# A change to a kernel

A Trainium2 kernel in raw Bass for eight cores. Each change is traced through the code before it is run; then its result is given, and at the end why.

## The inputs

From the reference program:

~~~python
D_MODEL = 1024
BATCH = 8
SEQ = 4096
DEPTH = 1
HEAD_DIM = 128
HEADS_PER_GROUP = 4
DILATED_GROUPS = ((128, 1), (512, 4), (2048, 16))
N_GROUPS = 3
N_ATTN_HEADS = N_GROUPS * HEADS_PER_GROUP
ATTN_WIDTH = N_ATTN_HEADS * HEAD_DIM
ATTN_OUT_WIDTH = HEADS_PER_GROUP * HEAD_DIM
BLOCK = 128
CONV_WIDTH = D_MODEL
CONV_K = 3
D_FF = 4 * D_MODEL
N_MOD = 6
IN_COLS = 3 * ATTN_WIDTH + 3 * CONV_WIDTH + 2 * D_MODEL
EPS = 1e-6
NEG_INF = -1e30
kernel_name = "hybrid_dilated_attn_shortconv_gated_block"
def setup_inputs(seed: int = 0) -> dict:
    key = jax.random.key(seed)
    ks = jax.random.split(key, 16)
    f32 = jnp.float32
    nrm = lambda k, shape, s: jax.random.normal(k, shape, f32) * s
    return {
        "x": jax.random.normal(ks[0], (BATCH, SEQ, D_MODEL), f32),
        "c": jax.random.normal(ks[1], (BATCH, D_MODEL), f32),
        "w_ada": nrm(ks[2], (DEPTH, D_MODEL, N_MOD * D_MODEL), D_MODEL ** -0.5),
        "b_ada": nrm(ks[3], (DEPTH, N_MOD * D_MODEL), 0.01),
        "g_norm_mix": 1.0 + nrm(ks[4], (DEPTH, D_MODEL), 0.02),
        "w_in": nrm(ks[5], (DEPTH, D_MODEL, IN_COLS), D_MODEL ** -0.5),
        "b_gate": nrm(ks[6], (DEPTH, 2 * D_MODEL), 0.01),
        "conv_w": nrm(ks[7], (DEPTH, CONV_K, CONV_WIDTH), CONV_K ** -0.5),
        "w_branch_attn": nrm(ks[8], (DEPTH, ATTN_OUT_WIDTH, D_MODEL), ATTN_OUT_WIDTH ** -0.5),
        "w_branch_conv": nrm(ks[9], (DEPTH, CONV_WIDTH, D_MODEL), CONV_WIDTH ** -0.5),
        "w_out": nrm(ks[10], (DEPTH, D_MODEL, D_MODEL), D_MODEL ** -0.5),
        "g_norm_mlp": 1.0 + nrm(ks[11], (DEPTH, D_MODEL), 0.02),
        "w_mlp_in": nrm(ks[12], (DEPTH, D_MODEL, D_FF), D_MODEL ** -0.5),
        "w_mlp_out": nrm(ks[13], (DEPTH, D_FF, D_MODEL), D_FF ** -0.5),
        "g_norm_final": 1.0 + nrm(ks[14], (D_MODEL,), 0.02),
    }
~~~

## The kernel

This version passes the check below. Parts that the changes do not touch are left out, as marked.

~~~python
import numpy as np
import concourse.bass as bass
import concourse.mybir as mybir
from concourse.alu_op_type import AluOpType as ALU
from concourse.bass_utils import run_bass_kernel_spmd
F32 = mybir.dt.float32
BF16 = mybir.dt.bfloat16
AF = mybir.ActivationFunctionType
D = 1024
S = 4096
NT = S // 128
KC = D // 128
DFF = 4096
IN_COLS = 9728
EPS = 1e-6
DIL = (1, 4, 16)
N_HEADS = 12
HEADS = [(j, g) for j in range(4) for g in range(3)]
NEG = -30000.0
ROWB = 415 * 512
LEAD = 18
PAIRS = ((0, 2), (2, 1), (3, 2), (5, 1), (6, 2), (8, 2), (10, 2), (12, 2), (14, 2))
class Kernel:
    def __init__(self):
        nc = self.nc = bass.Bass('TRN2', target_bir_lowering=False)
        self.big = nc.alloc_sbuf_tensor('big', [128, ROWB // 4], F32)
        self.ps = [nc.alloc_psum_tensor('ps%d' % b, [128, 512], F32) for b in range(8)]
        self.full = [nc.alloc_semaphore('bank%d_full' % b) for b in range(8)]
        self.free = [nc.alloc_semaphore('bank%d_free' % b) for b in range(8)]
        self.count = [0] * 8
        self.slot = {}
        self.turn = 0
        self.names = {}
        self.dram()
        self.sbuf()
    def sem(self, name):
        if name not in self.names:
            self.names[name] = self.nc.alloc_semaphore(name)
        return self.names[name]
    def dram(self):
        nc = self.nc
        io = self.io = {}
        for name, shape in (('x', [S, D]), ('ccol', [128, 8]), ('w_ada', [12, 128, 8, 512]), ('cols', [128, 48]),
# ... lines 44 to 47 left out
            io[name] = nc.dram_tensor(name, list(shape), F32, kind='ExternalInput').ap()
        io['out'] = nc.dram_tensor('out', [S, D], F32, kind='ExternalOutput').ap()
        for name, shape, dt in (('x1s', [S, D], F32), ('gbd', [2, 128, D], F32), ('fd', [16, 128, 32, 256], BF16),
                                ('hTd', [8, 128, 8, 512], BF16), ('h2d', [8, 128, 8, 512], BF16),
                                ('vd', [N_HEADS, 128, 32, 128], BF16), ('od', [4, 128, S], BF16)):
            io[name] = nc.dram_tensor(name, list(shape), dt, kind='Internal').ap()
    def f32(self, kb, n, parts=128):
        o = int(kb * 1024)
        assert o % 64 == 0 and o + 4 * n <= ROWB, (kb, n)
        return self.big[0:parts, o // 4: o // 4 + n]
    def bf16(self, kb, n):
        o = int(kb * 1024)
        assert o % 64 == 0 and o + 2 * n <= ROWB, (kb, n)
        return self.big[:, o // 4: o // 4 + n // 2].bitcast(BF16)
    def psf(self, b):
        return self.ps[b][:, :]
    def psb(self, b):
        return self.ps[b][:, :].bitcast(BF16)
    def sbuf(self):
        f32, bf16 = self.f32, self.bf16
        self.idb = bf16(207, 128)
        self.modc = f32(207.25, 32)
        self.onesb = bf16(0.25, 128)
        self.ones32 = f32(0.5, 128)
        self.bgate = f32(1.125, 16)
# ... lines 73 to 80 left out
        self.fx = [f32(68 + 4 * i, D) for i in range(4)]
        self.fxn = [bf16(84 + 2 * i, D) for i in range(4)]
        self.fjunk = bf16(92, D)
        self.id32 = f32(94, 128)
        self.wst = [f32(k, 8 * 512).rearrange('p (k n) -> p k n', k=8) for k in (100, 116, 180, 140)]
        self.acca = [[f32(k + 2 * e, 512) for e in range(2)] for k in (132, 136, 196, 200)]
        self.wv = [bf16(156 + 8 * i, 8 * 512).rearrange('p (k n) -> p k n', k=8) for i in range(3)]
        self.vst = [bf16(100 + 4 * i, 4 * 4 * 128).rearrange('p (j b e) -> p j b e', j=4, b=4) for i in range(8)]
        self.oTs = bf16(68, S)
        self.acc = f32(100, 2 * S).rearrange('p (c t) -> p c t', c=2)
        self.qT = [bf16(132, S), bf16(156, S)]
        self.kT = [bf16(140, S), bf16(164, S)]
        self.vt = [bf16(k, S).rearrange('p (b e) -> p b e', b=32) for k in (148, 172)]
        self.wq = [bf16(180 + 4 * i, 8 * 256).rearrange('p (k m n) -> p k m n', k=8, m=2) for i in range(2)]
        self.PT = [bf16(188 + i, 512) for i in range(3)]
        self.bias4 = [f32(192 + 2 * i, 512) for i in range(2)]
        self.sbt = [f32(196 + 2 * i, 512) for i in range(3)]
        self.gst = [f32(68 + 2 * i, 512) for i in range(2)]
        self.brow = [f32(72 + 2 * i, 512, 1) for i in range(2)]
        self.adst = [f32(76 + 8 * i, 4 * 512).rearrange('p (k n) -> p k n', k=4) for i in range(2)]
        self.tmpb = [f32(k, 512) for k in (92, 202, 204)]
        self.accb = [f32(94 + 2 * i, 512) for i in range(3)]
        self.wc = [bf16(k, 3 * 8 * 512).rearrange('p (m k n) -> p m k n', m=3, k=8) for k in (76, 4)]
        self.wgt = [[bf16(k, n * 256).rearrange('p (k n) -> p k n', n=256) for k, n in parts]
                    for parts in (((36, 12), (42, 16)), ((132, 12), (138, 16)), ((50, 12), (146, 16)), ((100, 12), (106, 16)))]
        self.wo = bf16(114, 8 * D).rearrange('p (k n) -> p k n', k=8)
        self.hc = [bf16(k, 8 * 512).rearrange('p (k t) -> p k t', k=8) for k in (28, 156)]
        self.yT = bf16(180, 8 * 512).rearrange('p (k t) -> p k t', k=8)
        self.ccs = f32(56, 512)
        self.ub = [f32(58 + 2 * i, 512) for i in range(2)]
        self.z = f32(62, 514)
# ... lines 112 to 135 left out
    def take(self, E, key, b=None):
        if b is None:
            b = self.turn % 8
            self.turn += 1
        n = self.count[b]
        self.count[b] += 1
        self.slot[key] = (b, n)
        if n:
            E.wait_ge(self.free[b], n)
        return b
    def fill(self, E, key):
        b = (0, 1, 7)[self.turn % 3]
        self.turn += 1
        return self.take(E, key, b)
    def wait_full(self, E, key):
        b, n = self.slot[key]
        E.wait_ge(self.full[b], n + 1)
        return b
    def wait_free(self, E, key):
        b, n = self.slot[key]
        E.wait_ge(self.free[b], n + 1)
    def pe(self, E):
        sem, full, psf, psb = self.sem, self.full, self.psf, self.psb
# ... lines 159 to 191 left out
        for gp in range(192):
# ... lines 193 to 242 left out
    def v_units(self, c):
        if c == 8:
            return [(2, 1, r) for r in range(16)]
        units = [(0, 4 * c + i, 0) for i in range(4)] + [(1, c, r) for r in range(4)]
        if 3 <= c <= 6:
            units += [(2, 0, 4 * (c - 3) + i) for i in range(4)]
        return units
    def v_rows(self, g, n, r, k):
        d = DIL[g]
        h, st = divmod(n * 128 * d + r, 2048)
        return self.hT[:, h, k, st:st + 127 * d + 1:d]
    def h_chunk(self, c):
        return self.hT[:, c // 4, :, (c % 4) * 512:(c % 4) * 512 + 512]
    def v_group(self, c, u):
        return (0, 2, 4, 6, 9, 12, 15, 18, 20)[c] + u // 4
    def conv_units(self, gp):
        n, c = LEAD, gp - 192 + LEAD
        return range((c * 24 + n - 1) // n, ((c + 1) * 24 + n - 1) // n) if c >= 0 else ()
    def pe_ada(self, E, q):
        E.wait_ge(self.sem('adB'), 15 * q + 15)
        b = self.fill(E, ('ada', q))
        if q < 4:
            E.wait_ge(self.sem('brow%d' % (q % 2)), 16 * (q // 2 + 1))
            E.matmul(self.psf(b), lhsT=self.ones32, rhs=self.accb[q % 3], start=True, stop=False)
            mm = E.matmul(self.psf(b), lhsT=self.ones32[0:1, 0:128], rhs=self.brow[q % 2], start=False, stop=True)
        else:
            for i in range(4):
                mm = E.matmul(self.psf(b)[:, i:i + 1], lhsT=self.accb[q % 3][:, i * 128:(i + 1) * 128],
                              rhs=self.ones32[:, 0:1], start=True, stop=True)
        mm.then_inc(self.full[b], 1)
    def pe_proj(self, E, hi, n):
        tc, m = divmod(n, 2)
        w = self.wq[hi % 2]
        if n == 0:
            E.wait_ge(self.sem('wq%d' % (hi % 2)), 16 * (hi // 2 + 1))
        b = self.fill(E, ('qk', hi, n))
        for k in range(8):
            mm = E.matmul(self.psf(b), lhsT=w[:, k, m, :], rhs=self.h_chunk(tc)[:, k, :], start=k == 0, stop=k == 7)
        mm.then_inc(self.full[b], 1)
    def pair(self, gp):
        hi, pm = divmod(gp, 16)
        nb = (S // DIL[HEADS[hi][1]]) // 128
        return hi, 2 * pm, 1 if (2 * pm) % nb == 0 else 0
    def v_at(self, hi, qb):
        d = DIL[HEADS[hi][1]]
        r, n = divmod(qb, (S // d) // 128)
        return self.vt[hi % 2][:, n * d + r, :]
    def pe_scores(self, E, gp):
        hi, qb, s0 = self.pair(gp)
        qT, kT = self.qT[hi % 2], self.kT[hi % 2]
        if gp % 16 == 0:
# ... lines 294 to 296 left out
        sc = self.psf(b)
        if not s0:
            E.matmul(sc[:, 0:128], lhsT=kT[:, (qb - 1) * 128:qb * 128], rhs=qT[:, qb * 128:(qb + 1) * 128],
                     start=True, stop=True)
        E.matmul(sc[:, 128:384], lhsT=kT[:, qb * 128:(qb + 1) * 128], rhs=qT[:, qb * 128:(qb + 2) * 128],
                 start=True, stop=True)
        mm = E.matmul(sc[:, 384:512], lhsT=kT[:, (qb + 1) * 128:(qb + 2) * 128],
                      rhs=qT[:, (qb + 1) * 128:(qb + 2) * 128], start=True, stop=True)
        mm.then_inc(self.full[b], 1)
    def pe_pv(self, E, gp):
        hi, qb, s0 = self.pair(gp)
        if gp % 16 == 0:
            E.wait_ge(self.sem('vt%d' % (hi % 2)), 16 * (hi // 2 + 1))
        E.wait_ge(self.sem('pt'), gp + 1)
        b = self.take(E, ('pv', gp), 5 + gp % 2)
        pb = self.psf(b)
        pt = self.PT[gp % 3]
        pt4 = pt.rearrange('p (b t q) -> p b t q', b=2, t=2)
        E.matmul(pb[:, 0:256], lhsT=self.v_at(hi, qb), rhs=pt[:, 128:384], start=True, stop=False)
        if not s0:
            E.matmul(pb[:, 0:128], lhsT=self.v_at(hi, qb - 1), rhs=pt[:, 0:128], start=False, stop=False)
        E.matmul(pb[:, 128:256], lhsT=self.v_at(hi, qb + 1), rhs=pt[:, 384:512], start=False, stop=True)
        if not s0:
            E.matmul(pb[:, 256:512], lhsT=self.onesb, rhs=pt4[:, :, 0, :], start=True, stop=False)
            mm = E.matmul(pb[:, 256:512], lhsT=self.onesb, rhs=pt4[:, :, 1, :], start=False, stop=True)
        else:
            E.matmul(pb[:, 256:512], lhsT=self.onesb, rhs=pt4[:, :, 1, :], start=True, stop=False)
            mm = E.matmul(pb[:, 384:512], lhsT=self.onesb, rhs=pt[:, 256:384], start=False, stop=True)
        mm.then_inc(self.full[b], 1)
    def pe_conv(self, E, t, n, bank):
        c, m = divmod(n, 3)
        if m == 0 and c == 0:
            E.wait_ge(self.sem('hc%d' % (t % 2)), 16 * (t // 2 + 1))
        if t == 0 and m == 0 and c % 4 == 0:
            E.wait_ge(self.sem('wc%d' % (c // 4)), 16)
        b = bank(E, (('cc', 'cx', 'cb')[m], t, c))
        for k in range(8):
            mm = E.matmul(self.psf(b), lhsT=self.wc[c // 4][:, (1, 2, 0)[m], k, (c % 4) * 128:(c % 4) * 128 + 128],
                          rhs=self.hc[t % 2][:, k, :], start=k == 0, stop=k == 7)
        mm.then_inc(self.full[b], 1)
    def pe_gate(self, E, t, f):
        self.pe_sigmoids(E, t, f)
        self.pe_branches(E, t, f)
    def pe_sigmoids(self, E, t, f):
        (wb, wg), c = self.wgt[f // 2], slice(128 * (f % 2), 128 * (f % 2) + 128)
        h = self.hc[t % 2]
        if t == 0 and f % 2 == 0:
            E.wait_ge(self.sem('wg%d' % (f // 2)), 32)
        for m, name in ((0, 'ga'), (8, 'gb')):
            b = self.take(E, (name, t, f))
            for k in range(8):
                mm = E.matmul(self.psf(b), lhsT=wg[:, m + k, c], rhs=h[:, k, :], start=k == 0, stop=k == 7)
            mm.then_inc(self.full[b], 1)
# ... lines 350 to 363 left out
    def pe_out(self, E, t, i):
        if i == 0:
            E.wait_ge(self.sem('mrg'), 8 * (t + 1))
            if t == 0:
                E.wait_ge(self.sem('wo'), 16)
        for half in range(2):
            b = self.take(E, ('o', t, i, half))
            for f in range(8):
                mm = E.matmul(self.psf(b), lhsT=self.mrg[:, f, i * 128:(i + 1) * 128],
                              rhs=self.wo[:, f, half * 512:(half + 1) * 512], start=f == 0, stop=f == 7)
            mm.then_inc(self.full[b], 1)
    def pe_flip(self, E, t):
        E.wait_ge(self.sem('xn2'), 4 * (t + 1))
        for kp in range(4):
            b = self.take(E, ('h2', t, kp))
            for kk in range(2):
                for i in range(4):
                    c0 = kk * 512 + i * 128
                    k = kp * 2 + kk
                    mm = E.transpose(out=self.psb(b)[:, c0:c0 + 128], in_=self.xn[i][:, k * 128:(k + 1) * 128],
                                     identity=self.idb)
            mm.then_inc(self.full[b], 1)
# ... lines 386 to 390 left out
        for name, wi, hi, bank in (('P1', 0, 0, 'a'), ('P6', 4, 4, 'x'), ('P2', 1, 1, 'a'), ('P7', 5, 5, 'x'),
                                   ('P5', 3, 3, 'y'), ('P4', 2, 6, 'x'), ('P3', 6, 2, 'y')):
# ... lines 393 to 429 left out
    def act(self, E):
        sem, free = self.sem, self.free
        E.wait_ge(sem('small'), 80)
        E.activation(out=self.c_sig, in_=self.c_sb, func=AF.Sigmoid).then_inc(sem('csig'), 1)
# ... lines 434 to 449 left out
        for gp in range(192):
# ... lines 451 to 467 left out
            if g == 0 and (hi == 0 or pm >= 8):
                b = self.wait_full(E, ('pv', gp))
                if hi:
                    E.wait_ge(sem('oT'), 8 * j)
# ... lines 472 to 506 left out
    def act_norm(self, E, g):
        E.wait_ge(self.sem('xo_add'), 4 * g + 4)
        for r in range(2):
            q = 2 * g + r
            if q:
                E.wait_ge(self.sem('sq3'), q)
            E.activation(out=self.junk2, in_=self.xo[q % 4], func=AF.Square,
                         accum_out=self.stat[q][:, 0:1]).then_inc(self.sem('sq3'), 1)
        for r in range(2):
            q = 2 * g + r
            E.wait_ge(self.sem('var3'), q + 1)
            E.activation(out=self.stat[q][:, 4:5], in_=self.stat[q][:, 0:1], func=AF.Sqrt).then_inc(self.sem('sd3'), 1)
    def act_row(self, E, i):
        st = self.stat[i]
        E.wait_ge(self.sem('fx%d' % (i % 4)), 16 * (i // 4 + 1))
        E.activation(out=self.fjunk, in_=self.fx[i % 4], func=AF.Square, accum_out=st[:, 0:1]).then_inc(self.sem('sq'), 1)
        E.wait_ge(self.sem('var'), i + 1)
        E.activation(out=st[:, 2:3], in_=st[:, 1:2], func=AF.Sqrt).then_inc(self.sem('sd'), 1)
    def act_hT(self, E, c):
        if c == 0:
            E.wait_ge(self.sem('modc'), 2)
        for kp in range(2):
            b = self.wait_full(E, ('xT', c, kp))
            for kk in range(2):
                k = kp * 2 + kk
                op = E.activation(out=self.h_chunk(c)[:, k, :], in_=self.psb(b)[:, kk * 512:(kk + 1) * 512], func=AF.Identity,
                                  bias=self.modc[:, 8 + k:9 + k], scale=self.modc[:, k:k + 1])
            op.then_inc(self.free[b], 1)
    def act_v(self, E, c, u):
        gi = self.v_group(c, u)
        b = self.wait_full(E, ('v', c, u))
        if gi >= 8:
            E.wait_ge(self.sem('vst%d' % (gi % 8)), 16 * (gi // 8))
        E.activation(out=self.vst[gi % 8][:, :, u % 4, :], in_=self.psf(b).rearrange('p (j e) -> p j e', j=4),
                     func=AF.Copy).then_inc(self.free[b], 1)
    def act_bias(self, E, hi):
        j, g = HEADS[hi]
        if hi >= 2:
            self.wait_free(E, ('sc', (hi - 2) * 16 + 15))
        E.dma_start(out=self.bias4[hi % 2], in_=self.io['abias'][4 * g + j]).then_inc(self.sem('bias%d' % (hi % 2)), 16)
    def qk_view(self, hi, n):
        tc, m = divmod(n, 2)
        d = DIL[HEADS[hi][1]]
        dst = (self.qT, self.kT)[m][hi % 2].rearrange('p (r l) -> p r l', r=d)
        return dst[:, :, tc * (512 // d):(tc + 1) * (512 // d)]
    def act_proj(self, E, hi, n):
        b = self.wait_full(E, ('qk', hi, n))
        if n < 2 and hi == 1:
            self.wait_full(E, ('v', 8, 15))
        if n < 2 and hi >= 2:
            self.wait_full(E, ('sc', (hi - 2) * 16 + 15))
        E.activation(out=self.qk_view(hi, n), in_=self.psf(b).rearrange('p (m r) -> p r m', r=DIL[HEADS[hi][1]]),
                     func=AF.Copy, scale=float(128 ** -0.5) if n % 2 == 0 else 1.0).then_inc(self.free[b], 1)
    def act_exp(self, E, gp):
        hi, qb, s0 = self.pair(gp)
        v = slice(s0 * 128, 512)
        if gp >= 3:
            self.wait_full(E, ('pv', gp - 3))
        self.wait_free(E, ('sc', gp))
        E.activation(out=self.PT[gp % 3][:, v], in_=self.sbt[gp % 3][:, v], func=AF.Exp).then_inc(self.sem('pt'), 1)
    def act_ada(self, E, q):
        b = self.wait_full(E, ('ada', q))
        if q >= 2:
            E.wait_ge(self.sem('gst%d' % (q % 2)), 16)
        E.activation(out=self.gst[q % 2], in_=self.psf(b), func=AF.Copy).then_inc(self.free[b], 1)
    def act_den(self, E, j, s):
        if s == 0:
            self.wait_free(E, ('pv', 48 * j + 46))
            self.wait_free(E, ('pv', 48 * j + 47))
        den = self.acc[:, 1, s * 512:(s + 1) * 512]
        E.activation(out=den, in_=den, func=AF.Ln).then_inc(self.sem('ln'), 1)
        E.wait_ge(self.sem('ln'), 8 * j + s + 1)
        E.activation(out=den, in_=den, func=AF.Exp, scale=-1.0).then_inc(self.sem('rden'), 1)
    def act_conv(self, E, t, n):
# ... lines 581 to 587 left out
        else:
            self.wait_free(E, ('cx',) + divmod(v - 1, 8))
        if t >= 2 and c == 0:
            E.wait_ge(self.sem('h2d'), 16 * (t - 1))
        E.activation(out=self.ccs, in_=self.psf(b), func=AF.Copy).then_inc(self.free[b], 1)
    def act_gate(self, E, t, f):
        v = t * 8 + f
        b = self.wait_full(E, ('ga', t, f))
        if v >= 2:
            E.wait_ge(self.sem('mrg'), v - 1)
        if v == 1:
            E.wait_ge(self.sem('oT'), 32)
        E.activation(out=self.sa[v % 2], in_=self.psf(b), func=AF.Sigmoid,
                     bias=self.bgate[:, f:f + 1]).then_inc(self.free[b], 1)
        b = self.wait_full(E, ('gb', t, f))
        E.activation(out=self.sb[v % 2], in_=self.psf(b), func=AF.Sigmoid,
                     bias=self.bgate[:, 8 + f:9 + f]).then_inc(self.free[b], 1)
    def act_squares(self, E, t):
        sums = self.stat[t]
        if t:
            self.wait_full(E, ('h2', t - 1, 3))
        else:
            E.wait_ge(self.sem('od3b'), 16)
        for i in range(4):
            E.wait_ge(self.sem('x1'), (t * 4 + i) * 2 + 2)
            E.activation(out=self.xn[i], in_=self.xt[i], func=AF.Square,
                         accum_out=sums[:, i:i + 1]).then_inc(self.sem('sq2'), 1)
    def act_sd2(self, E, t):
        sums = self.stat[t]
        E.wait_ge(self.sem('var2'), t + 1)
        E.activation(out=sums[:, 4:8], in_=sums[:, 0:4], func=AF.Sqrt).then_inc(self.sem('sd2'), 1)
    def act_flip(self, E, t):
        if t < 7:
# ... lines 621 to 631 left out
    def act_p1(self, E, n):
        G, i = divmod(n, 8)
        for s in range(2):
            b = self.wait_full(E, ('P1', G, 2 * i + s))
            if n:
                E.wait_ge(self.sem('relu'), 8 * n - 2)
            E.activation(out=self.pv1[s][0], in_=self.psf(b), func=AF.Copy).then_inc(self.free[b], 1)
    def act_mlp_in(self, E, G, i):
# ... lines 640 to 642 left out
        for m, (name, at) in enumerate((('P2', None), ('P5', 2), ('P4', 0), ('P3', 1))):
            if m == 3 and n < 31:
                self.act_p1(E, n + 1)
            for s in range(2):
# ... lines 647 to 650 left out
                elif k >= 2:
                    E.wait_ge(self.sem('sq_f'), 6 * n + (2 * m + s - 3 if m else 0))
                if m == 0:
                    b = self.wait_full(E, (name, G, p))
# ... lines 655 to 659 left out
    def dve(self, E):
        sem, free = self.sem, self.free
        E.wait_ge(sem('small'), 80)
        E.tensor_copy(out=self.idb, in_=self.id32).then_inc(sem('consts'), 1)
        E.memset(self.onesb, 1.0).then_inc(sem('consts'), 1)
        E.memset(self.ones32, 1.0).then_inc(sem('consts'), 1)
        E.wait_ge(sem('csig'), 1)
        E.tensor_tensor(out=self.cact, in0=self.c_sb, in1=self.c_sig, op=ALU.mult).then_inc(sem('cact'), 1)
# ... lines 668 to 674 left out
        ps = self.psf(b)
        E.tensor_tensor(out=self.modc[:, 8:16], in0=ps[:, 0:8], in1=self.cols[:, 16:24], op=ALU.add).then_inc(sem('modc'), 1)
        self.dve_scale(E, self.modc[:, 0:8], ps[:, 8:16], self.cols[:, 24:32], self.cols[:, 0:8], b)
        self.dve_hT(E, 0)
# ... lines 679 to 694 left out
        for gp in range(192):
# ... lines 696 to 712 left out
            elif hi and pm < 8:
                b = self.wait_full(E, ('pv', gp))
                E.wait_ge(sem('oT'), 8 * (j - 1) + pm // 2 + 1)
                E.tensor_copy(out=self.acc[:, :, pm * 256:(pm + 1) * 256],
                              in_=self.psf(b).rearrange('p (c t) -> p c t', c=2)).then_inc(free[b], 1)
# ... lines 718 to 754 left out
    def dve_var(self, E, i):
        st = self.stat[i]
        E.wait_ge(self.sem('sq'), i + 1)
        E.tensor_scalar(out=st[:, 1:2], in0=st[:, 0:1], scalar1=1.0 / D, scalar2=EPS, op0=ALU.mult,
                        op1=ALU.add).then_inc(self.sem('var'), 1)
    def dve_row(self, E, i):
        st = self.stat[i]
        c, r = divmod(i, 4)
        E.wait_ge(self.sem('sd'), i + 1)
        E.reciprocal(out=st[:, 3:4], in_=st[:, 2:3]).then_inc(self.sem('rstd'), 1)
        if c and r < 3:
            E.wait_ge(self.sem('xTd'), 3 * (c - 1) + r + 1)
        if c and r == 3:
            self.wait_full(E, ('xT', c - 1, 3))
        E.wait_ge(self.sem('rstd'), i + 1)
        E.tensor_scalar(out=self.fxn[r], in0=self.fx[r], scalar1=st[:, 3:4], scalar2=None,
                        op0=ALU.mult).then_inc(self.sem('xn'), 1)
    def dve_ada_sums(self, E, cg):
        w = self.wst[cg]
        for k in range(8):
# ... lines 775 to 780 left out
            else:
                E.wait_ge(self.sem('adA'), 8 * cg + k - 1)
                E.scalar_tensor_tensor(out=a, in0=w[:, k, :], scalar=self.cact[:, k:k + 1], in1=a, op0=ALU.mult,
                                       op1=ALU.add).then_inc(self.sem('adA'), 1)
    def dve_scale(self, E, out, ps, bias, gain, b):
        E.scalar_tensor_tensor(out=out, in0=ps, scalar=1.0, in1=bias, op0=ALU.add, op1=ALU.add).then_inc(self.free[b], 1)
        self.wait_free(E, 'modc')
        E.tensor_tensor(out=out, in0=out, in1=gain, op=ALU.mult).then_inc(self.sem('modc'), 1)
    def dve_hT(self, E, c):
        if c == 0:
            E.wait_ge(self.sem('modc'), 2)
        for kp in range(2, 4):
            b = self.wait_full(E, ('xT', c, kp))
            for kk in range(2):
                k = kp * 2 + kk
                op = E.tensor_scalar(out=self.h_chunk(c)[:, k, :], in0=self.psb(b)[:, kk * 512:(kk + 1) * 512],
                                     scalar1=self.modc[:, k:k + 1], scalar2=self.modc[:, 8 + k:9 + k], op0=ALU.mult,
                                     op1=ALU.add)
            op.then_inc(self.free[b], 1)
    def dve_v(self, E, c, u):
        gi = self.v_group(c, u)
        b = self.wait_full(E, ('v', c, u))
        if gi >= 8:
            E.wait_ge(self.sem('vst%d' % (gi % 8)), 16 * (gi // 8))
        E.tensor_copy(out=self.vst[gi % 8][:, :, u % 4, :],
                      in_=self.psf(b).rearrange('p (j e) -> p j e', j=4)).then_inc(self.free[b], 1)
    def dve_proj(self, E, hi, n):
        b = self.wait_full(E, ('qk', hi, n))
        if n < 2 and hi == 1:
            self.wait_full(E, ('v', 8, 15))
        if n < 2 and hi >= 2:
            self.wait_full(E, ('sc', (hi - 2) * 16 + 15))
        E.tensor_copy(out=self.qk_view(hi, n),
                      in_=self.psf(b).rearrange('p (m r) -> p r m', r=DIL[HEADS[hi][1]])).then_inc(self.free[b], 1)
    def dve_ada(self, E, q):
        b = self.wait_full(E, ('ada', q))
        ps = self.psf(b)[:, 0:4]
# ... lines 818 to 827 left out
    def dve_scores(self, E, gp):
        hi, qb, s0 = self.pair(gp)
        v = slice(s0 * 128, 512)
        if gp % 16 == 0:
            E.wait_ge(self.sem('bias%d' % (hi % 2)), 16 * (hi // 2 + 1))
        b = self.wait_full(E, ('sc', gp))
        if gp >= 3:
            E.wait_ge(self.sem('pt'), gp - 2)
        E.tensor_tensor(out=self.sbt[gp % 3][:, v], in0=self.psf(b)[:, v], in1=self.bias4[hi % 2][:, v],
                        op=ALU.add).then_inc(self.free[b], 1)
    def dve_pv(self, E, gp):
        hi, qb, s0 = self.pair(gp)
        d = DIL[HEADS[hi][1]]
        if gp % 16 == 0:
            self.wait_free(E, ('pv', gp - 1))
            self.wait_free(E, ('pv', gp - 2))
            self.wait_free(E, ('pv', gp - 9))
        r, n = divmod(qb, (S // d) // 128)
        st = r + d * 128 * n
        av = self.acc[:, :, st:st + 255 * d + 1:d]
        b = self.wait_full(E, ('pv', gp))
        E.tensor_tensor(out=av, in0=self.psf(b).rearrange('p (c t) -> p c t', c=2), in1=av,
                        op=ALU.add).then_inc(self.free[b], 1)
    def dve_oT(self, E, j, s):
        if s == 0:
            if j:
                E.wait_ge(self.sem('od%d' % (j - 1)), 16)
            else:
                E.wait_ge(self.sem('gst0'), 32)
                E.wait_ge(self.sem('gst1'), 32)
        sl = slice(s * 512, (s + 1) * 512)
        E.wait_ge(self.sem('rden'), 8 * j + s + 1)
        E.tensor_tensor(out=self.oTs[:, sl], in0=self.acc[:, 0, sl], in1=self.acc[:, 1, sl],
                        op=ALU.mult).then_inc(self.sem('oT'), 1)
# ... lines 862 to 864 left out
        sem = self.sem
# ... lines 866 to 883 left out
    def dve_gate(self, E, t, f):
        s = (t * 8 + f) % 2
        b = self.wait_full(E, ('yc', t, f))
        self.wait_free(E, ('gb', t, f))
        E.tensor_tensor(out=self.sb[s], in0=self.psf(b), in1=self.sb[s], op=ALU.mult).then_inc(self.free[b], 1)
        b = self.wait_full(E, ('ya', t, f))
        E.tensor_tensor(out=self.sa[s], in0=self.psf(b), in1=self.sa[s], op=ALU.mult).then_inc(self.free[b], 1)
    def dve_out(self, E, t):
        sem = self.sem
# ... lines 893 to 913 left out
    def dve_norm2(self, E, t):
        sem = self.sem
        sums = self.stat[t]
        E.wait_ge(sem('sq2'), 4 * (t + 1))
        E.tensor_scalar(out=sums[:, 0:4], in0=sums[:, 0:4], scalar1=1.0 / D, scalar2=EPS, op0=ALU.mult,
                        op1=ALU.add).then_inc(sem('var2'), 1)
        E.wait_ge(sem('sd2'), t + 1)
        E.reciprocal(out=sums[:, 8:12], in_=sums[:, 4:8]).then_inc(sem('rstd2'), 1)
        E.wait_ge(sem('rstd2'), t + 1)
        for i in range(4):
            E.tensor_scalar(out=self.xn[i], in0=self.xt[i], scalar1=sums[:, 8 + i:9 + i], scalar2=None,
                            op0=ALU.mult).then_inc(sem('xn2'), 1)
    def dve_h2_sums(self, E, G):
        b11, b21, b22, t1, t2, t3, t4 = self.hs[G % 2]
        E.wait_ge(self.sem('hs%d' % (G % 2)), 64 * (G // 2 + 1))
        E.tensor_tensor(out=t3, in0=b22, in1=t1, op=ALU.subtract).then_inc(self.sem('hT3'), 1)
        E.wait_ge(self.sem('hT3'), G + 1)
        E.tensor_tensor(out=t1, in0=t1, in1=b11, op=ALU.subtract).then_inc(self.sem('hT1'), 1)
        E.wait_ge(self.sem('hT1'), G + 1)
        E.tensor_tensor(out=t2, in0=b22, in1=t1, op=ALU.subtract).then_inc(self.sem('hT2'), 1)
        E.wait_ge(self.sem('hT2'), G + 1)
        E.tensor_tensor(out=t4, in0=b21, in1=t2, op=ALU.subtract).then_inc(self.sem('hT4'), 1)
    def dve_w1(self, E, q):
        a11, a12, a22, s1, s2, s3, s4 = [self.w1t[q][:, i] for i in range(7)]
        done = self.sem('w1s')
        E.wait_ge(self.sem('w1_%d' % q), 16)
        E.tensor_tensor(out=s3, in0=a11, in1=s1, op=ALU.subtract).then_inc(done, 1)
        E.wait_ge(done, 4 * q + 1)
        E.tensor_tensor(out=s1, in0=s1, in1=a22, op=ALU.add).then_inc(done, 1)
        E.wait_ge(done, 4 * q + 2)
        E.tensor_tensor(out=s2, in0=s1, in1=a11, op=ALU.subtract).then_inc(done, 1)
        E.wait_ge(done, 4 * q + 3)
        E.tensor_tensor(out=s4, in0=a12, in1=s2, op=ALU.subtract).then_inc(done, 1)
    def dve_w2(self, E, q):
        b11, b21, t1, b22, t2, t3, t4 = [self.w2t[q][:, :, i, :] for i in range(7)]
        done = self.sem('w2s')
        E.wait_ge(self.sem('w2_%d' % q), 32)
        E.tensor_tensor(out=t3, in0=b22, in1=t1, op=ALU.subtract).then_inc(done, 1)
        E.wait_ge(done, 4 * q + 1)
        E.tensor_tensor(out=t1, in0=t1, in1=b11, op=ALU.subtract).then_inc(done, 1)
        E.wait_ge(done, 4 * q + 2)
        E.tensor_tensor(out=t2, in0=b22, in1=t1, op=ALU.subtract).then_inc(done, 1)
        E.wait_ge(done, 4 * q + 3)
        E.tensor_tensor(out=t4, in0=b21, in1=t2, op=ALU.subtract).then_inc(done, 1)
    def fst_of(self, n):
        return self.fst[2 if n == 1 else n % 2]
    def dve_mlp_in(self, E, G, i):
        n = G * 8 + i
        sem = self.sem
# ... lines 963 to 989 left out
    def dve_f_sums(self, E, g):
        (fl, fh), (s1, s2, s3, s4) = self.fa[g % 2], self.fs
        ta, tb = slice(0, 128), slice(128, 256)
        sem = self.sem
        E.wait_ge(sem('fa%d' % (g % 2)), 32 * (g // 2 + 1))
        if g:
            self.wait_full(E, ('P5', 'o', g - 1))
        else:
            self.wait_full(E, ('P3', 2, 15))
        E.tensor_tensor(out=s1, in0=fl[:, :, tb], in1=fh[:, :, tb], op=ALU.add).then_inc(sem('fs'), 1)
        E.tensor_tensor(out=s3, in0=fl[:, :, ta], in1=fl[:, :, tb], op=ALU.subtract).then_inc(sem('fs'), 1)
        E.wait_ge(sem('fs'), 4 * g + 1)
        E.tensor_tensor(out=s2, in0=s1, in1=fl[:, :, ta], op=ALU.subtract).then_inc(sem('fs'), 1)
    def dve_f_last(self, E, g):
        fh, (s1, s2, s3, s4) = self.fa[g % 2][1], self.fs
        if g:
            self.wait_full(E, ('P3', 'o', g - 1))
        else:
            self.wait_full(E, ('P3', 3, 15))
        E.wait_ge(self.sem('fs'), 4 * g + 3)
        E.tensor_tensor(out=s4, in0=fh[:, :, 0:128], in1=s2, op=ALU.subtract).then_inc(self.sem('fs'), 1)
    def dve_mlp_out(self, E, g):
        sem = self.sem
# ... lines 1013 to 1015 left out
        if g:
            E.wait_ge(sem('xo_add'), 4 * g)
        else:
            E.wait_ge(sem('relu'), 256)
        E.tensor_tensor(out=u2, in0=self.psf(b), in1=p1, op=ALU.add).then_inc(self.free[b], 1)
        if g:
            self.dve_norm(E, g - 1)
        else:
            E.wait_ge(sem('g2b'), 16)
        b = self.wait_full(E, ('P2', 'o', g))
        E.tensor_tensor(out=c1, in0=self.psf(b), in1=self.g2b[:, 0:512], op=ALU.mult).then_inc(self.free[b], 1)
        b = self.wait_full(E, ('P7', 'o', g))
        E.tensor_tensor(out=u3, in0=self.psf(b), in1=p1, op=ALU.add).then_inc(self.free[b], 1)
        b = self.wait_full(E, ('P5', 'o', g))
        self.wait_free(E, ('P7', 'o', g))
        E.tensor_tensor(out=u3, in0=self.psf(b), in1=u3, op=ALU.add).then_inc(self.free[b], 1)
# ... lines 1032 to 1034 left out
        E.tensor_tensor(out=p1, in0=self.psf(b), in1=p1, op=ALU.add).then_inc(self.free[b], 1)
        b = self.wait_full(E, ('P3', 'o', g))
        E.tensor_tensor(out=u2, in0=self.psf(b), in1=u2, op=ALU.add).then_inc(self.free[b], 1)
        if g < 15:
            self.dve_f_last(E, g + 1)
        else:
            self.dve_norm(E, 15)
    def dve_norm(self, E, g):
# ... lines 1043 to 1052 left out
        if g == 0:
            E.wait_ge(sem('gfb'), 16)
        for q in (2 * g, 2 * g + 1):
            x, st = self.xo[q % 4], self.stat[q]
            E.wait_ge(sem('rstd3'), q + 1)
            E.scalar_tensor_tensor(out=x, in0=x, scalar=st[:, 8:9], in1=self.gfb, op0=ALU.mult,
                                   op1=ALU.mult).then_inc(sem('xo_out'), 1)
    def pool(self, E):
        sem, io = self.sem, self.io
        for g in range(3):
            E.wait_ge(sem('wst%d' % (1, 7, 7)[g]), 16)
            E.dma_start(out=self.wv[g], in_=io['wv'][g]).then_inc(sem('wv%d' % g), 16)
        E.wait_ge(sem('adA'), 32)
        self.pool_wq(E, 0)
        self.pool_wq(E, 1)
        for hi in range(12):
            if hi + 2 < 12:
                self.pool_wq(E, hi + 2)
            if hi < 4:
                self.pool_ada(E, 2 * hi)
                self.pool_ada(E, 2 * hi + 1)
            if hi == 6:
                for q in (5, 6, 7):
                    self.wait_free(E, ('ada', q))
                self.pool_wc(E, 0)
            if hi == 10:
                E.wait_ge(sem('hTd'), 128)
                self.wait_full(E, ('qk', 11, 7))
                self.pool_wc(E, 1)
                self.wait_full(E, ('qk', 11, 15))
                self.pool_wg(E, 0)
                self.wait_full(E, ('pv', 175))
                self.pool_wg(E, 1)
                self.pool_wg(E, 2)
            if hi == 11:
                for c in range(8):
                    self.pool_conv(E, 0, c)
        E.wait_ge(sem('oT'), 32)
        self.pool_wg(E, 3)
        E.dma_start(out=self.wo, in_=io['w_out']).then_inc(sem('wo'), 16)
        for f in range(8):
            self.pool_gate(E, 0, f)
        for t in range(1, 8):
            for c in range(8):
                self.pool_conv(E, t, c)
            if t == 7:
                self.wait_full(E, ('cb', 7, 7))
                for q in range(4):
                    self.pool_w1(E, q)
            for f in range(8):
                self.pool_gate(E, t, f)
                if t == 7 and f in (1, 5):
# ... lines 1105 to 1136 left out
            E.tensor_tensor(out=u3, in0=u3, in1=g2[:, hi], op=ALU.mult).then_inc(sem('xo_g2'), 1)
            E.wait_ge(sem('xo_g2'), 3 * g + 1)
            E.tensor_tensor(out=xb[:, hi], in0=xb[:, hi], in1=u3, op=ALU.add).then_inc(sem('xo_add'), 1)
            self.wait_free(E, ('P4', 'o', g))
            E.tensor_tensor(out=p1, in0=p1, in1=g2[:, lo], op=ALU.mult).then_inc(sem('xo_g2'), 1)
            E.wait_ge(sem('xo_g2'), 3 * g + 2)
            E.tensor_tensor(out=xb[:, lo], in0=xb[:, lo], in1=p1, op=ALU.add).then_inc(sem('xo_add'), 1)
            self.wait_free(E, ('P3', 'o', g))
            E.tensor_tensor(out=u2, in0=u2, in1=g2[:, hi], op=ALU.mult).then_inc(sem('xo_g2'), 1)
            E.wait_ge(sem('xo_g2'), 3 * g + 3)
            E.tensor_tensor(out=xa[:, hi], in0=xa[:, hi], in1=u2, op=ALU.add).then_inc(sem('xo_add'), 1)
    def pool_wq(self, E, hi):
        if hi >= 2:
            self.wait_full(E, ('qk', hi - 2, 15))
        E.dma_start(out=self.wq[hi % 2], in_=self.io['wqk'][hi]).then_inc(self.sem('wq%d' % (hi % 2)), 16)
    def pool_ada(self, E, q):
        done = self.sem('adB')
        acc = self.accb[q % 3]
        def product(k):
            if k % 4 == 0:
                E.wait_ge(self.sem('adst%d' % (k // 4)), 16 * (q + 1))
            if k == 0 and q >= 3:
                self.wait_free(E, ('ada', q - 3))
            if k >= 4:
                E.wait_ge(done, 15 * q + 2 * k - 4)
            elif q and k:
                E.wait_ge(done, 15 * q)
            E.tensor_scalar(out=acc if k == 0 else self.tmpb[k % 3], in0=self.adst[k // 4][:, k % 4, :],
                            scalar1=self.cact[:, k:k + 1], scalar2=0.0, op0=ALU.mult, op1=ALU.add).then_inc(done, 1)
        def total(k):
            E.wait_ge(done, 15 * q + 2 * k)
            E.tensor_tensor(out=acc, in0=acc, in1=self.tmpb[k % 3], op=ALU.add).then_inc(done, 1)
        product(0)
        product(1)
        for k in range(2, 8):
            product(k)
            total(k - 1)
        total(7)
    def pool_wc(self, E, h):
        E.dma_start(out=self.wc[h], in_=self.io['wcv'][h]).then_inc(self.sem('wc%d' % h), 16)
    def pool_wg(self, E, q):
        for part, k0, k1 in ((1, 12, 28), (0, 0, 12)):
            E.dma_start(out=self.wgt[q][part], in_=self.io['wg'][q][:, k0:k1, :]).then_inc(self.sem('wg%d' % q), 16)
    def pool_w1(self, E, q):
        p, n, _ = self.wtile[q]
        E.dma_start(out=self.w1t[q][:, 0:4].rearrange('p q k n -> p (q k n)'),
                    in_=self.io['w1'][:, p:p + n].rearrange('p j q k n -> p (j q k n)')).then_inc(self.sem('w1_%d' % q), 16)
    def pool_w2(self, E, q):
        j, n, _ = self.wtile[q]
        for p in range(j, j + n):
            self.wait_full(E, ('P3', 3, p))
        for at in (0, 2):
            E.dma_start(out=self.w2t[q][:, :, at:at + 2, :], in_=self.io['w2'][:, j:j + n, at:at + 2, :]
                        ).then_inc(self.sem('w2_%d' % q), 16)
    def pool_conv(self, E, t, c):
        v = t * 8 + c
        sem = self.sem
        z, u, cr = self.z, self.ub[v % 2], self.carry[c]
        if v == 0:
            self.wait_full(E, ('qk', 11, 15))
        if v:
            E.wait_ge(sem('tap2'), v)
            E.wait_ge(sem('tap0'), v)
        if t >= 2 and c == 0:
            E.wait_ge(sem('h2d'), 16 * (t - 1))
        if t == 0:
            E.memset(z[:, 0:2], 0.0).then_inc(sem('head'), 1)
        else:
            E.wait_ge(sem('carry'), v - 7)
            E.tensor_copy(out=z[:, 0:2], in_=cr).then_inc(sem('head'), 1)
        self.wait_free(E, ('cx', t, c))
        if v >= 2:
            self.wait_free(E, ('cb',) + divmod(v - 2, 8))
        E.wait_ge(sem('head'), v + 1)
        E.tensor_scalar(out=u, in0=z[:, 0:512], scalar1=self.convw[:, c * 3:c * 3 + 1], scalar2=0.0, op0=ALU.mult,
                        op1=ALU.add).then_inc(sem('tap0'), 1)
        E.tensor_copy(out=cr, in_=z[:, 512:514]).then_inc(sem('carry'), 1)
    def pool_gate(self, E, t, f):
        s = (t * 8 + f) % 2
        self.wait_free(E, ('ya', t, f))
        E.tensor_tensor(out=self.mrg[:, f, :], in0=self.sa[s], in1=self.sb[s], op=ALU.add).then_inc(self.sem('mrg'), 1)
    def sp(self, E):
# ... lines 1219 to 1228 left out
        for i in range(4, 8):
            self.sp_row(E, i)
        for c in range(9):
            if c < 6:
                for i in range(4):
                    self.sp_row(E, 4 * (c + 2) + i)
            for q in range(len(self.v_units(c)) // 4):
                self.sp_v(E, c, 4 * q)
        self.sp_vt(E, 0)
        for t in range(8):
            E.dma_start(out=io['hTd'][t], in_=self.h_chunk(t)).then_inc(sem('hTd'), 16)
        for hi in range(12):
            if hi < 11:
                self.sp_vt(E, hi + 1)
            if hi == 0:
                self.sp_brow(E, 0)
                self.sp_brow(E, 1)
            if 1 <= hi <= 2:
                for q in (2 * hi - 2, 2 * hi - 1):
                    self.wait_free(E, ('ada', q))
                    E.dma_start(out=io['gbd'][q // 2][:, (q % 2) * 512:(q % 2) * 512 + 512], in_=self.gst[q % 2]
                                ).then_inc(sem('gst%d' % (q % 2)), 16)
                    if hi == 1:
                        self.sp_brow(E, q + 2)
            if hi < 4:
                for q in (2 * hi, 2 * hi + 1):
                    self.sp_adst(E, q)
            j, g = HEADS[hi]
            if j and g == 0:
                E.wait_ge(sem('oT'), 8 * j)
                E.dma_start(out=io['od'][j - 1], in_=self.oTs).then_inc(sem('od%d' % (j - 1)), 16)
        self.wait_full(E, ('qk', 11, 7))
        E.wait_ge(sem('hTd'), 128)
        self.sp_h(E, 0)
        self.wait_full(E, ('sc', 191))
        self.sp_h(E, 1)
        self.wait_full(E, ('pv', 191))
        E.wait_ge(sem('gst0'), 32)
        E.wait_ge(sem('gst1'), 32)
        E.dma_start(out=self.g1b, in_=io['gbd'][0]).then_inc(sem('g1b'), 16)
        E.wait_ge(sem('oT'), 25)
# ... lines 1270 to 1275 left out
        E.dma_start(out=io['od'][3][:, 512:S], in_=self.oTs[:, 512:S]).then_inc(sem('od3b'), 16)
        E.wait_ge(sem('pt'), 192)
        for t in range(1, 8):
            self.sp_x(E, t - 1)
# ... lines 1280 to 1320 left out
    def sp_row(self, E, i):
        if i >= 4:
            E.wait_ge(self.sem('xn'), i - 3)
        E.dma_start(out=self.fx[i % 4], in_=self.io['x'][i * 128:(i + 1) * 128, :]).then_inc(self.sem('fx%d' % (i % 4)), 16)
    def sp_v(self, E, c, u):
        for i in range(4):
            self.wait_free(E, ('v', c, u + i))
        g, n, r = self.v_units(c)[u]
        gi = self.v_group(c, u)
        b0 = n * DIL[g] + r
        E.dma_start(out=self.io['vd'][4 * g:4 * g + 4, :, b0:b0 + 4, :].rearrange('j p b e -> p j (b e)'),
                    in_=self.vst[gi % 8].rearrange('p j b e -> p j (b e)')).then_inc(self.sem('vst%d' % (gi % 8)), 16)
    def sp_vt(self, E, hi):
        j, g = HEADS[hi]
        if hi < 3:
            for c in range(9):
                for u in range(0, len(self.v_units(c)), 4):
                    if self.v_units(c)[u][0] == g:
                        gi = self.v_group(c, u)
                        E.wait_ge(self.sem('vst%d' % (gi % 8)), 16 * (gi // 8 + 1))
        if hi == 1:
            self.wait_full(E, ('v', 8, 15))
        if hi >= 2:
            self.wait_full(E, ('pv', 16 * hi - 17))
        E.dma_start(out=self.vt[hi % 2], in_=self.io['vd'][4 * g + j]).then_inc(self.sem('vt%d' % (hi % 2)), 16)
    def sp_brow(self, E, q):
        if q >= 2:
            self.wait_full(E, ('ada', q - 2))
        E.dma_start(out=self.brow[q % 2], in_=self.io['brow'][:, q * 512:(q + 1) * 512]).then_inc(self.sem('brow%d' % (q % 2)), 16)
    def sp_adst(self, E, q):
        cg = (4, 5, 10, 11, 6, 7, 8, 9)[q]
        for h in range(2):
            if q:
                E.wait_ge(self.sem('adB'), 15 * q - 15 + (5, 13)[h])
            E.dma_start(out=self.adst[h], in_=self.io['w_ada'][cg][:, 4 * h:4 * h + 4, :]).then_inc(self.sem('adst%d' % h), 16)
    def sp_h(self, E, t):
        if t >= 2:
            self.wait_full(E, ('gb', t - 2, 7))
        E.dma_start(out=self.hc[t % 2], in_=self.io['hTd'][t]).then_inc(self.sem('hc%d' % (t % 2)), 16)
    def sp_oT(self, E, t):
        E.dma_start(out=self.oTc, in_=self.io['od'][:, :, t * 512:(t + 1) * 512].rearrange('j p t -> p j t')
                    ).then_inc(self.sem('oTc'), 16)
    def sp_x(self, E, t):
        for i in range(4):
            if t:
                E.wait_ge(self.sem('x1s%d' % i), 16 * t)
                E.wait_ge(self.sem('xn2'), 4 * (t - 1) + i + 1)
            r = t * 512 + i * 128
            E.dma_start(out=self.xt[i], in_=self.io['x'][r:r + 128, :]).then_inc(self.sem('xt%d' % i), 16)
    def sp_x1(self, E, t):
        for i in range(4):
            r = t * 512 + i * 128
            E.wait_ge(self.sem('x1'), (t * 4 + i) * 2 + 2)
            E.dma_start(out=self.io['x1s'][r:r + 128, :], in_=self.xt[i]).then_inc(self.sem('x1s%d' % i), 16)
    def sp_h2d(self, E, t):
        self.wait_free(E, ('h2', t, 3))
        E.dma_start(out=self.io['h2d'][t], in_=self.h2s).then_inc(self.sem('h2d'), 16)
# ... lines 1378 to 1391 left out
    def sp_fst(self, E, n):
        G, i = divmod(n, 8)
        E.wait_ge(self.sem('sq_f'), 6 * n + 6)
        self.wait_free(E, ('P2', G, 2 * i))
        self.wait_free(E, ('P2', G, 2 * i + 1))
        for s in range(4):
            fhi, thi = s // 2, s % 2
            g0 = G * 4 + thi * 2
            j0 = fhi * 16 + 2 * i
            E.dma_start(out=self.io['fd'][g0:g0 + 2, :, j0:j0 + 2, :].rearrange('g p j t -> p g j t'),
                        in_=self.fst_of(n)[:, s]).then_inc(self.sem('fst%d' % (n % 2)), 16)
    def sp_f(self, E, g):
        if g >= 16:
            return
        if g >= 2:
            self.wait_full(E, ('P3', 'o', g - 2))
# ... lines 1408 to 1415 left out
    def sp_xo(self, E, g):
        if g >= 16:
            return
        if g >= 2:
            E.wait_ge(self.sem('out%d' % (g % 2)), 32 * (g // 2))
        for q in (2 * g, 2 * g + 1):
            E.dma_start(out=self.xo[q % 4], in_=self.io['x1s'][q * 128:(q + 1) * 128, :]
                        ).then_inc(self.sem('xo%d' % (g % 2)), 16)
# ... lines 1424 to 1426 left out
            def _(E):
                self.pe(E)
            @block.scalar
            def _(E):
                self.act(E)
            @block.vector
            def _(E):
                self.dve(E)
            @block.gpsimd
            def _(E):
                self.pool(E)
            @block.sync
            def _(E):
                self.sp(E)
        return self.nc
def build_program():
    return Kernel().build()
# ... lines 1444 to 1504 left out
_CACHE = {}
def kernel(**inputs):
    if 'nc' not in _CACHE:
        _CACHE['nc'] = build_program()
    nc = _CACHE['nc']
    cores = list(range(8))
    in_maps = make_in_maps(inputs, cores)
    res = run_bass_kernel_spmd(nc, in_maps, core_ids=cores)
    return np.stack([np.asarray(r['out'], dtype=np.float32) for r in res.results], axis=0)
~~~

## The check

Each version is built for the chip and then run in the instruction-level simulator with its race detector on. The run must end, and the outputs must be finite and agree with the reference within bounds. A version can fail by a data race, a semaphore race, a deadlock, NaN or inf, wrong values, a read of memory that it has not written, or a refusal by the build. The simulator fills memory that was never written with NaN and refuses most reads of bytes that still belong to an earlier tile.

## Change 1, to the kernel above

~~~diff
--- before.py
+++ after.py
@@ -93,6 +93,7 @@
         self.vt = [bf16(k, S).rearrange('p (b e) -> p b e', b=32) for k in (148, 172)]
         self.wq = [bf16(180 + 4 * i, 8 * 256).rearrange('p (k m n) -> p k m n', k=8, m=2) for i in range(2)]
         self.PT = [bf16(188 + i, 512) for i in range(3)]
+        self.PS = [bf16(k, 256).rearrange('p (b q) -> p b q', b=2) for k in (191, 191.5, 206.5)]
         self.bias4 = [f32(192 + 2 * i, 512) for i in range(2)]
         self.sbt = [f32(196 + 2 * i, 512) for i in range(3)]
         self.gst = [f32(68 + 2 * i, 512) for i in range(2)]
@@ -317,12 +318,14 @@
             E.matmul(pb[:, 0:128], lhsT=self.v_at(hi, qb - 1), rhs=pt[:, 0:128], start=False, stop=False)
         E.matmul(pb[:, 128:256], lhsT=self.v_at(hi, qb + 1), rhs=pt[:, 384:512], start=False, stop=True)
         if not s0:
-            E.matmul(pb[:, 256:512], lhsT=self.onesb, rhs=pt4[:, :, 0, :], start=True, stop=False)
-            mm = E.matmul(pb[:, 256:512], lhsT=self.onesb, rhs=pt4[:, :, 1, :], start=False, stop=True)
+            E.wait_ge(self.sem('ps'), self.sums(gp + 1))
+            mm = E.matmul(pb[:, 256:512], lhsT=self.onesb, rhs=self.PS[gp % 3], start=True, stop=True)
         else:
             E.matmul(pb[:, 256:512], lhsT=self.onesb, rhs=pt4[:, :, 1, :], start=True, stop=False)
             mm = E.matmul(pb[:, 384:512], lhsT=self.onesb, rhs=pt[:, 256:384], start=False, stop=True)
         mm.then_inc(self.full[b], 1)
+    def sums(self, gp):
+        return sum(1 for i in range(gp) if not self.pair(i)[2])
     def pe_conv(self, E, t, n, bank):
         c, m = divmod(n, 3)
         if m == 0 and c == 0:
@@ -1065,28 +1068,36 @@
         E.wait_ge(sem('adA'), 32)
         self.pool_wq(E, 0)
         self.pool_wq(E, 1)
-        for hi in range(12):
-            if hi + 2 < 12:
+        for gp in range(192):
+            hi, pm = divmod(gp, 16)
+            if pm == 0 and hi + 2 < 12:
                 self.pool_wq(E, hi + 2)
-            if hi < 4:
-                self.pool_ada(E, 2 * hi)
-                self.pool_ada(E, 2 * hi + 1)
-            if hi == 6:
+            if hi < 4 and pm:
+                for i in range(30 * hi + 2 * pm - 2, 30 * hi + 2 * pm):
+                    self.pool_ada(E, *divmod(i, 15))
+            if gp == 96:
                 for q in (5, 6, 7):
                     self.wait_free(E, ('ada', q))
                 self.pool_wc(E, 0)
-            if hi == 10:
+            if gp == 167:
                 E.wait_ge(sem('hTd'), 128)
                 self.wait_full(E, ('qk', 11, 7))
                 self.pool_wc(E, 1)
+            if gp == 176:
                 self.wait_full(E, ('qk', 11, 15))
                 self.pool_wg(E, 0)
                 self.wait_full(E, ('pv', 175))
                 self.pool_wg(E, 1)
                 self.pool_wg(E, 2)
-            if hi == 11:
-                for c in range(8):
-                    self.pool_conv(E, 0, c)
+            for n in self.conv_units(gp):
+                if n % 3 == 1:
+                    self.pool_conv(E, 0, n // 3)
+            if not self.pair(gp)[2]:
+                pt4 = self.PT[gp % 3].rearrange('p (b t q) -> p b t q', b=2, t=2)
+                E.wait_ge(sem('pt'), gp + 1)
+                if gp >= 3:
+                    self.wait_full(E, ('pv', gp - 3))
+                E.tensor_tensor(out=self.PS[gp % 3], in0=pt4[:, :, 0, :], in1=pt4[:, :, 1, :], op=ALU.add).then_inc(sem('ps'), 1)
         E.wait_ge(sem('oT'), 32)
         self.pool_wg(E, 3)
         E.dma_start(out=self.wo, in_=io['w_out']).then_inc(sem('wo'), 16)
@@ -1149,10 +1160,11 @@
         if hi >= 2:
             self.wait_full(E, ('qk', hi - 2, 15))
         E.dma_start(out=self.wq[hi % 2], in_=self.io['wqk'][hi]).then_inc(self.sem('wq%d' % (hi % 2)), 16)
-    def pool_ada(self, E, q):
+    def pool_ada(self, E, q, r):
         done = self.sem('adB')
         acc = self.accb[q % 3]
-        def product(k):
+        if r < 2 or (r < 13 and r % 2 == 0):
+            k = r if r < 2 else r // 2 + 1
             if k % 4 == 0:
                 E.wait_ge(self.sem('adst%d' % (k // 4)), 16 * (q + 1))
             if k == 0 and q >= 3:
@@ -1163,15 +1175,10 @@
                 E.wait_ge(done, 15 * q)
             E.tensor_scalar(out=acc if k == 0 else self.tmpb[k % 3], in0=self.adst[k // 4][:, k % 4, :],
                             scalar1=self.cact[:, k:k + 1], scalar2=0.0, op0=ALU.mult, op1=ALU.add).then_inc(done, 1)
-        def total(k):
+        else:
+            k = 7 if r == 14 else (r - 1) // 2
             E.wait_ge(done, 15 * q + 2 * k)
             E.tensor_tensor(out=acc, in0=acc, in1=self.tmpb[k % 3], op=ALU.add).then_inc(done, 1)
-        product(0)
-        product(1)
-        for k in range(2, 8):
-            product(k)
-            total(k - 1)
-        total(7)
     def pool_wc(self, E, h):
         E.dma_start(out=self.wc[h], in_=self.io['wcv'][h]).then_inc(self.sem('wc%d' % h), 16)
     def pool_wg(self, E, q):
@@ -1241,6 +1248,7 @@
             if hi < 11:
                 self.sp_vt(E, hi + 1)
             if hi == 0:
+                self.sp_adst(E, 0)
                 self.sp_brow(E, 0)
                 self.sp_brow(E, 1)
             if 1 <= hi <= 2:
@@ -1251,7 +1259,7 @@
                     if hi == 1:
                         self.sp_brow(E, q + 2)
             if hi < 4:
-                for q in (2 * hi, 2 * hi + 1):
+                for q in (2 * hi + 1, 2 * hi + 2):
                     self.sp_adst(E, q)
             j, g = HEADS[hi]
             if j and g == 0:
@@ -1348,6 +1356,8 @@
             self.wait_full(E, ('ada', q - 2))
         E.dma_start(out=self.brow[q % 2], in_=self.io['brow'][:, q * 512:(q + 1) * 512]).then_inc(self.sem('brow%d' % (q % 2)), 16)
     def sp_adst(self, E, q):
+        if q > 7:
+            return
         cg = (4, 5, 10, 11, 6, 7, 8, 9)[q]
         for h in range(2):
             if q:
~~~

### Trace

1. The diff, in order.
 - `sbuf`: new `self.PS`, three bf16 tiles `[128, 2, 128]` (512 bytes each) at 191, 191.5 and 206.5 KiB.
 - `pe_pv`: for pairs with `s0 == 0`, two denominator matmuls become one, with rhs `self.PS[gp % 3]`, behind a wait on new semaphore `ps`. New helper `sums`.
 - `pool`: the loop over 12 heads becomes a loop over 192 pairs. It carries `pool_ada` pieces, `pool_wc`, `pool_wg`, conv units and the new add that increments `ps`.
 - `pool_ada(q, r)`: one instruction per call instead of fifteen.
 - `sp`: `sp_adst(0)` goes first, and then heads 0 to 3 load `2*hi+1` and `2*hi+2`; `sp_adst` returns for q > 7.

2. Space for `PS`. `ROWB` is 415*512 = 212480 bytes, or 207.5 KiB. `PT` ends at 191 KiB (188 + 3). `PS[0]` is 195584..196096 and `PS[1]` 196096..196608, which is exactly where `bias4` starts (192 KiB). `PS[2]` is 211456..211968, ending at `idb` (207 KiB). `tmpb` ends at 206 KiB. All starts are multiples of 64. The printed tiles sharing these bytes are early: `wst[2]` covers 180..196 KiB. Pool waits `adA` 32 before the loop, so those reads are over. Parts of `sbuf` are left out, so tiles there cannot be compared.

3. Are the new operands legal? The add reads two SBUF bf16 views and writes SBUF, and the Trainium skill bars GpSimd only from PSUM, under the PSUM rules. Views are `[128, 2, 128]` on all three sides. The matmul rhs streams 256 columns into `pb[:, 256:512]`, within one bank. Closed.

4. Is the sum the right one? `PT` columns are 0:128 (previous keys, query qb), 128:256 (keys qb, query qb), 256:384 (keys qb, query qb+1), 384:512 (keys qb+1, query qb+1). With `b=2, t=2`, adding t=0 and t=1 gives each query block its two key blocks. The ones-matmul then sums over partitions as before. One extra bf16 rounding is small and not systematic. For `s0 == 1`, columns 0:128 may be stale, but Pool skips that pair and PE keeps the old path.

5. Does the matmul flag order still hold? The `start=True` matmul on 256:512 clears the bank's written bits, as the PSUM page warns, but the numerator matmuls on 0:256 have already been issued and none follows. A single matmul with start and stop is complete.

6. `ps` counts. gp 0 has qb 0 and is an s0 pair: no increment and no wait. gp 1: `sums(2)` = 1, and Pool's first add makes 1. At gp 174, hi 10, qb 28, nb 8: 28 % 8 = 4, so there is an add and a wait covering exactly the adds to 174. The last, gp 191, is hi 11, d = 16, nb 2: qb 30 % 2 = 0, s0, with no add. Only Pool increments, in order, so no other increment can meet the wait.

7. Can `PS` be overwritten too soon? Pool at gp waits `pv` gp-3, whose increment is on the last matmul, the one that reads `PS`. If gp-3 was s0, the earlier read is still before it in PE order. Can `PT` be overwritten while Pool reads? `act_exp(gp+3)` waits full of `pv` gp, whose final matmul followed the wait on `ps`. So Pool's read is finished. Both close.

8. `pool_ada` by hand. r = 0, 1 give products 0, 1; r = 2 product 2; r = 3 total 1; r = 4 product 3; r = 12 product 7; r = 13 total 6; r = 14 total 7. This is the old order. Product 4 waits `15*q + 4`, where total 1 is the fourth increment, so `tmpb[1]` is free. hi 0, pm 1 gives i = 0, 1; pm 8 gives 14, 15; pm 15 gives 28, 29. hi 3, pm 15 gives 118, 119, the end of q = 7. All 120 pieces run once.

9. `adst` reuse. `sp_adst(q)` waits `15*q - 15 + 5` (product 3 is the fifth) and `+ 13` (product 7 is the thirteenth). SP's head 0 now issues q = 0, 1, 2, head 1 issues 3 and 4, head 2 issues 5 and 6, head 3 issues 7; 8 returns. Each load is issued once in order, so `16 * (q + 1)` still matches.

10. Can SP and Pool lock? In head 0, SP waits `adB` 28, reached in Pool gp 14. It then waits `pv` 15 for `sp_vt(2)`, needed only at pv 32. In head 1, SP waits for `ada` 0 and 1 to be freed, then loads q = 3, which Pool starts at gp 24 (i = 45). q = 2 starts at gp 17 from a load already issued in head 0, so `ada` 1 need not be finished by then. In head 2, `ada` 2 and 3 must be free before q = 5 starts at gp 40; q = 3 ended at gp 31. In head 3, q = 7 is issued before the `oT` wait and starts at gp 56.

11. Can PE and Pool lock over `pe_ada`? Pool finishes q = 0 at gp 8, q = 1 at gp 15, q = 2 at gp 24, q = 3 at gp 31. PE must place `pe_ada(1)` after it can feed Pool gp 15 and before pv 24, and `pe_ada(3)` similarly between 31 and 40. PE's loop is left out, so the placement cannot be read. The moved `adst` loads fit a placement in those windows but do not prove it.

12. Other Pool waits ahead of an add. `pool_wq(hi + 2)` at pm 0 waits `qk` hi 15, which must precede the head's scores; pm 0 is always s0, so pv there needs no add. At gp 96, `ada` 5, 6, 7 ended in Pool at gp 47, 56, 63. At gp 167 `qk` 11 7 must precede pv 167. At gp 174, `conv_units` gives n = 0, 1, so `pool_conv(0, 0)` waits `qk` 11 15 and the release of `cx` before the add that pv 174 needs. The old act and dve conv units use the same gp numbering. The order inside those loops is left out, so this stays a possible cycle and not a shown one. At gp 176 the wait on pv 175 follows add 175, so it closes.

13. Weighing. Memory, counts, flags and values all close on printed lines. The residual risk is a cycle through Pool, now inside the PE chain, at the `ada` slots or at gp 167 and 174; no printed line shows one. The riskiest new access is Pool's read of `PT` while ACT recycles it, closed by `self.wait_full(E, ('pv', gp - 3))` in `act_exp` behind PE's `ps` wait. The forecast is that the version passes, with deadlock the chief alternative.

Verdict before the run: it passes the check (chance of passing: 71 in 100).

### Result

The version passed the check. It also gave the right result on a Trainium2 chip.

## Why change 1 passed

A near version deadlocked:

~~~text
DeadlockException: Deadlock detected!
simulate(): machine quiescent with 5 timeline(s) still parked — deadlock:
  Core 0: PE waits for PL, PL waits for SP, SP waits for PE.
  Core 0: PE is stuck at I-1786 (EventSemaphore, just before kernel.py:322): ps (Sem127) is 14 and must be >= 15. PL I-22473 (TensorTensor, kernel.py:1099) would add 1, but comes 6 instructions after I-22467, where PL is stuck; 93 more instructions would add to it.
[cut]
~~~

From that version to this one:

~~~diff
--- before.py
+++ after.py
@@ -1073,6 +1073,7 @@
             if pm == 0 and hi + 2 < 12:
                 self.pool_wq(E, hi + 2)
-            for i in range(2 * gp, min(2 * gp + 2, 120)):
-                self.pool_ada(E, *divmod(i, 15))
+            if hi < 4 and pm:
+                for i in range(30 * hi + 2 * pm - 2, 30 * hi + 2 * pm):
+                    self.pool_ada(E, *divmod(i, 15))
             if gp == 96:
                 for q in (5, 6, 7):
@@ -1248,4 +1249,5 @@
                 self.sp_vt(E, hi + 1)
             if hi == 0:
+                self.sp_adst(E, 0)
                 self.sp_brow(E, 0)
                 self.sp_brow(E, 1)
@@ -1258,5 +1260,5 @@
                         self.sp_brow(E, q + 2)
             if hi < 4:
-                for q in (2 * hi, 2 * hi + 1):
+                for q in (2 * hi + 1, 2 * hi + 2):
                     self.sp_adst(E, q)
             j, g = HEADS[hi]
@@ -1355,4 +1357,6 @@
         E.dma_start(out=self.brow[q % 2], in_=self.io['brow'][:, q * 512:(q + 1) * 512]).then_inc(self.sem('brow%d' % (q % 2)), 16)
     def sp_adst(self, E, q):
+        if q > 7:
+            return
         cg = (4, 5, 10, 11, 6, 7, 8, 9)[q]
         for h in range(2):
~~~

The riskiest place is the loop that Pool's adds close with SP and PE. `pe_pv` of a pair with `s0 == 0` now waits for `ps`, and Pool reaches that add only after its `pool_ada` pieces, which wait for SP's `adst` loads.

In the near version Pool at gp 15 runs i = 30, that is q = 2, piece 0, which waits `adst0` for 48. SP issues `sp_adst(2)` only in head 1, behind `sp_vt(2)`, which waits for the full of `pv` 15. PE at gp 15 needs `sums(16)` = 15. The message shows this ring: PE at `ps` 14 of 15, Pool six instructions short of its add, "PL waits for SP, SP waits for PE". All adds number 4 × (15 + 12 + 0) = 108, so 93 remain after the fifteenth, as printed. Its printed part names no SP instruction, so that link is read from the code.

Here gp 15 runs i = 28 and 29, the end of q = 1. Piece 30 falls at gp 17, and `for q in (2 * hi + 1, 2 * hi + 2):` puts `sp_adst(2)` in head 0, before the wait on `pv` 15. Its last wait, `adB` 28, is met in gp 14. The rule, from code and message: a load that Pool needs before an add must not stand on SP behind a wait for the result of that add. Either half alone was not run.

The trace in hindsight. The forecast was right. Step 10 decided it: "q = 2 starts at gp 17 from a load already issued in head 0" is the exact link the near version lacked. One detail of step 11 is false: its windows are too narrow. Pairs 24 and 40 have `s0 == 1`, so their `pe_pv` does not wait for `ps`; the first adds that a Pool parked at gp 24 or gp 40 would hold back are those of gp 25 and gp 49. The recounts hold: `adB` 28 at gp 14; q = 3, 5, 7 first at gp 24, 40, 56; ends of q = 5, 6, 7 at gp 47, 56, 63; `PS` at 195584, 196096 and 211456. Steps 11 and 12 rested on the left-out loops of `pe`, `act` and `dve` and said so, and step 2 on unprinted lines of `sbuf`. The clean run, with a right result on the chip, settles the doubts about the `ada` slots and about gp 167 and 174 for this program.

To carry over. When work on one queue is moved into a chain that another engine waits on, take the first trip that needs each load and check that the queue issuing the load is not parked on a result of that same trip.
